# A change to a kernel

A Trainium2 kernel in Tile for eight cores. Each change is traced through the code before it is run; then its result is given, and at the end why.

## The inputs

From the reference program:

~~~python
D_MODEL = 1024
BATCH = 1
SEQ = 256
DEPTH = 2
N_A_LAYERS = DEPTH // 2
N_B_LAYERS = DEPTH - N_A_LAYERS
HEAD_DIM = 64
SB_HEADS = D_MODEL // HEAD_DIM
NSA_HEADS = D_MODEL // HEAD_DIM
NSA_KV_GROUPS = 4
NSA_HPG = NSA_HEADS // NSA_KV_GROUPS
CMP_LEN = 32
CMP_STRIDE = 16
CMP_HIDDEN = 256
SEL_LEN = 64
SEL_TOPK = 16
WINDOW = 512
D_FF = 4 * D_MODEL
ROPE_THETA = 500000.0
ROT_DIM = HEAD_DIM // 4
Q_BLOCK = 128
NORM_EPS = 1e-5
NEG = -1e30
FORCED_SCORE = 1e6
kernel_name = "yoco_stickbreaking_nsa_hybrid"
_drawn_inputs = setup_float32
def setup_float32(seed: int = 0) -> dict:
    key = jax.random.key(0)
    ks = jax.random.split(key, 16)
    f32 = jnp.float32
    def w(k, shape, fan_in):
        return jax.random.normal(k, shape, f32) * fan_in ** -0.5
    x = jax.random.normal(ks[0], (BATCH, SEQ, D_MODEL), f32)
    norm_gain = 1.0 + 0.02 * jax.random.normal(ks[1], (DEPTH, 2, D_MODEL), f32)
    sb_w_qkv = w(ks[2], (N_A_LAYERS, D_MODEL, 3 * SB_HEADS * HEAD_DIM), D_MODEL)
    sb_w_o = w(ks[3], (N_A_LAYERS, SB_HEADS * HEAD_DIM, D_MODEL), SB_HEADS * HEAD_DIM)
    kv_norm = 1.0 + 0.02 * jax.random.normal(ks[4], (D_MODEL,), f32)
    nsa_w_kv = w(ks[5], (D_MODEL, 3 * 2 * NSA_KV_GROUPS * HEAD_DIM), D_MODEL)
    cmp_pos = 0.1 * jax.random.normal(ks[6], (2, CMP_LEN, HEAD_DIM), f32)
    cmp_w1 = w(ks[7], (2, CMP_LEN * HEAD_DIM, CMP_HIDDEN), CMP_LEN * HEAD_DIM)
    cmp_w2 = w(ks[8], (2, CMP_HIDDEN, HEAD_DIM), CMP_HIDDEN)
    nsa_w_q = w(ks[9], (N_B_LAYERS, D_MODEL, NSA_HEADS * HEAD_DIM + 3 * NSA_HEADS), D_MODEL)
    nsa_gate_b = 0.1 * jax.random.normal(ks[10], (N_B_LAYERS, 3 * NSA_HEADS), f32)
    nsa_w_o = w(ks[11], (N_B_LAYERS, NSA_HEADS * HEAD_DIM, D_MODEL), NSA_HEADS * HEAD_DIM)
    mlp_w1 = w(ks[12], (DEPTH, D_MODEL, D_FF), D_MODEL)
    mlp_w2 = w(ks[13], (DEPTH, D_FF, D_MODEL), D_FF)
    final_norm = 1.0 + 0.02 * jax.random.normal(ks[14], (D_MODEL,), f32)
    return {"x": x, "norm_gain": norm_gain, "sb_w_qkv": sb_w_qkv, "sb_w_o": sb_w_o,
            "kv_norm": kv_norm, "nsa_w_kv": nsa_w_kv, "cmp_pos": cmp_pos, "cmp_w1": cmp_w1,
            "cmp_w2": cmp_w2, "nsa_w_q": nsa_w_q, "nsa_gate_b": nsa_gate_b, "nsa_w_o": nsa_w_o,
            "mlp_w1": mlp_w1, "mlp_w2": mlp_w2, "final_norm": final_norm}
def setup_float32(seed=0):
    import zlib
    import numpy as np
    out = dict(_drawn_inputs(seed))
    spreads = {}
    factors = {'kv_norm': 8.0, 'cmp_pos': 3.185, 'nsa_gate_b': 6.347, 'final_norm': 2.868}
    for name, (base, spread) in spreads.items():
        noise = np.random.default_rng([zlib.crc32(name.encode()), seed]).standard_normal(out[name].shape)
        drawn = base * np.exp(spread * noise) if base else spread * noise
        out[name] = __import__('jax').numpy.asarray(drawn.astype(out[name].dtype))
    for name, factor in factors.items():
        out[name] = (out[name] * factor).astype(out[name].dtype)
    return out
def setup_inputs():
    return {k: jnp.asarray(v).astype(jnp.bfloat16) for k, v in setup_float32(0).items()}
~~~

## The kernel

This version passes the check below. Parts that the changes do not touch are left out, as marked.

~~~python
import numpy as np
import ml_dtypes
import concourse.bass as bass
from contextlib import ExitStack
from concourse import mybir
BF = mybir.dt.bfloat16
F32 = mybir.dt.float32
AF = mybir.ActivationFunctionType
ALU = mybir.AluOpType
AX = mybir.AxisListType
GROUPS = [list(range(8))]
EPS = 1e-5
NEG = -1e30
ALL = ("core_a", "core_b", "hbm")
def input_shard_spec():
    return {
        "sb_w_o": (None, None, ALL),
        "nsa_w_o": (None, None, ALL),
        "mlp_w1": (None, None, ALL),
        "mlp_w2": (None, ALL, None),
    }
N_START, N_PX, N_ATT, N_WO, N_UP, N_SUM, N_NSA, N_CMP = 3, 0, 2, 4, 0, 0, 0, 3
def const_tables():
# ... lines 24 to 33 left out
    other = (i + 64) % 128
# ... lines 35 to 37 left out
    m_cmp_q = np.concatenate([m_cmp[:128], m_cmp[128:]], axis=1)
# ... lines 39 to 60 left out
    for p in range(128):
        d = p % 64
        if d < 16:
            cos[p] = np.cos(ang[d % 8])
            sin[p] = np.sin(ang[d % 8]) * (1.0 if d < 8 else -1.0)
    some = np.ones((128, 2))
    some[:, 0] = i >= 31
    same = np.where(i[:, None] % 16 == i[None, :] % 16, 1.0, 0.0)
    return tables, np.concatenate([cos, sin, some], axis=1).astype(np.float32), same.astype(np.float32)
def kernel(tc, ins, outs):
    with ExitStack() as es:
        es.enter_context(tc.manual_schedule())
        build(es, tc, ins, outs[0])
def build(es, tc, ins, out):
    nc = tc.nc
    tables, f32_np, same_np = const_tables()
    W = es.enter_context(tc.sbuf_pool(name="weights", bufs=1))
    S = es.enter_context(tc.sbuf_pool(name="state", bufs=1))
    T = es.enter_context(tc.sbuf_pool(name="temps", bufs=2))
    P = es.enter_context(tc.psum_pool(name="psum", bufs=1))
    def one(name):
        return P.tile([128, 512], F32, tag="one", name=name, bufs=3)
    def two(name):
        return P.tile([128, 2, 512], F32, tag="two", name=name, bufs=2)
    mm = nc.tensor.matmul
    act = nc.scalar.activation
    dve = nc.vector
    pool = nc.gpsimd
    def halves(name, shape, dtype=BF):
        return [S.tile(shape, dtype, name=f"{name}_{t}") for t in range(2)]
    o_all = [halves(f"o_all{l}", [128, 8, 128]) for l in range(2)]
    h_all = [halves(f"h_all{l}", [128, 8, 128]) for l in range(3)]
    s_all = [S.tile([128, 8, 2], F32, name=f"s_all{l}") for l in range(3)]
    y_all = [halves(f"y_all{l}", [128, 8, 128]) for l in range(2)]
    f_all = halves("f_all", [128, 8, 128])
    shared = [t[:] for pair in (*o_all, *h_all, *y_all, s_all, f_all) for t in pair]
    cc = es.enter_context(tc.collective(replica_groups=GROUPS, shared_outs=shared, sems=19))
    sems = iter(cc.sems)
    def gather(dst, src, pat="R p f -> S p R f", **sizes):
        sem = next(sems)
        inc = cc.remote_dma_broadcast_einops(dst, src, remote_sem=sem, repeat=pat, sizes=sizes or None)
        cc.wait_inc(sem, inc, acquire=[dst])
    def a2a(dst, src, pat="R P S F -> S P R F"):
        sem = next(sems)
        inc = cc.remote_dma_broadcast_einops(dst, src, remote_sem=sem, rearrange=pat)
        cc.wait_inc(sem, inc, acquire=[dst])
    gate = [None]
    def dma(dst, src, eng=None):
        i = (eng or nc.sync).dma_start(out=dst, in_=src)
        if gate[0] is not None and eng is None:
            tc.add_manual_dep(
                i.ins, gate[0].ins.name,
                mybir.DependencyInfo(mybir.DependencyClass.Sync, mybir.DependencyReason.DATA),
                reason="keep bulk loads behind the exchange")
            gate[0] = None
        return i
    x_nat = halves("x_nat", [128, 1024])
    xv = ins["x"][0].rearrange("(t p) d -> p t d", p=128)
    C = {}
    cbt = {}
    for name, (a, where) in tables.items():
        cbt[name] = (W.tile(list(a.shape), BF, name="cb_" + name), nc.inline_tensor(a, name="tab_" + name))
        for key, (lo, hi) in where.items():
            C[key] = cbt[name][0][:, lo:hi]
    rows = W.tile([32, 128], BF, name="rows")
    rows2 = W.tile([40, 128], BF, name="rows2")
    rows3 = W.tile([8, 128], BF, name="rows3")
    w_qk = [W.tile([128, 4, 128], BF, name=f"w_qk{i}") for i in range(4)]
    w_v = [W.tile([128, 4, 128], BF, name=f"w_v{h}") for h in range(2)]
    qkv_v = ins["sb_w_qkv"][0].rearrange("(k p) (j c) -> p k j c", p=128, j=3)
    x_sl = S.tile([128, 2, 128], BF, name="x_sl")
    w_o = [W.tile([128, 8, 128], BF, name=f"w_o{l}") for l in range(2)]
    w_1 = [[W.tile([128, 2, 512], BF, name=f"w_1{l}{h}") for h in range(4)] for l in range(2)]
    w_2 = [[W.tile([128, 1024], BF, name=f"w_2{l}{h}") for h in range(4)] for l in range(2)]
    w_kv = [W.tile([128, 8, 128], BF, name=f"w_kv{s}") for s in range(2)]
    w_vv = [W.tile([128, 4, 128], BF, name=f"w_vv{h}") for h in range(2)]
    w_q = [W.tile([128, 4, 128], BF, name=f"w_q{h}") for h in range(2)]
    w_g = W.tile([128, 8, 48], BF, name="w_g")
    w_c1 = [[W.tile([128, 4, 256], BF, name=f"w_c1{c}{i}") for i in range(4)] for c in range(2)]
    w_c2 = W.tile([128, 2, 2, 64], BF, name="w_c2")
    w_c2k = W.tile([128, 2, 2, 64], BF, name="w_c2k")
    gate_b = W.tile([128, 48], BF, name="gate_b")
    cf = W.tile([128, f32_np.shape[1]], F32, name="cf")
    c_f32 = nc.inline_tensor(f32_np, name="tab_f32")
    same = W.tile([128, 128], F32, name="same")
    c_same = nc.inline_tensor(same_np, name="tab_same")
    dma(x_nat[0][:], xv[:, 0, :])
    dma(rows[:], ins["norm_gain"].rearrange("l j (k p) -> (l j k) p", p=128), nc.scalar)
    dma(x_nat[1][:], xv[:, 1, :], nc.scalar)
    pid = nc.sync.partition_id()
    pid_dve = nc.vector.partition_id()
    grp = pid // 2
    nc.scalar.preload_act_table_set("natural_log_exp_and_others")
    def load_wo(l, src):
        dma(w_o[l][:], src.rearrange("(p k) c -> p k c", p=128))
    def load_w1(l, h):
        dma(w_1[l][h][:], ins["mlp_w1"][l].rearrange("(k p) f -> p k f", p=128)[:, 2 * h:2 * h + 2, :])
    def load_w2(l, h):
        dma(w_2[l][h][:], ins["mlp_w2"][l].rearrange("(k p) f -> p k f", p=128)[:, h, :])
    kvv = ins["nsa_w_kv"].rearrange("(k p) (j g d) -> p k j g d", p=128, j=6, g=4)
    def load_kv(slot):
        s, half = divmod(slot, 2)
        jc = (0, 1, 2, 4, 3, 5)[slot]
        src = kvv[:, :, jc, bass.ds(grp, 1), :].squeeze(2)
        cols = slice(half * 64, (half + 1) * 64)
        if s < 2:
            dma(w_kv[s][:, :, cols], src)
        else:
            for h in range(2):
                dma(w_vv[h][:, :, cols], src[:, 4 * h:4 * h + 4, :])
    nqv = ins["nsa_w_q"][0].rearrange("(k p) c -> p k c", p=128)
    c1v = ins["cmp_w1"].rearrange("c (j p) e -> c p j e", p=128)
    def load_c1(h, c):
        dma(w_c1[c][h][:], c1v[c, :, 4 * h:4 * h + 4, :])
# ... lines 175 to 190 left out
    fill_w = S.tile([128, 512], BF, name="fill_w")
    dve.memset(fill_w[:], 0.0)
    fill_p = P.tile([128, 512], F32, tag="fill", name="fill_p", bufs=1)
    def warm(n):
        for _ in range(n):
            mm(fill_p[:], fill_w[:, 0:128], fill_w[:], start=True, stop=True)
    EYE = S.tile([128, 128], BF, name="eye")[:]
    eye32 = S.tile([128, 128], F32, name="eye32")
# ... lines 199 to 202 left out
    C["m_keyrow"] = S.tile([128, 128], BF, name="m_keyrow")[:]
    C["m_qrow"] = S.tile([128, 128], BF, name="m_qrow")[:]
    C["swap"] = S.tile([128, 128], BF, name="swap")[:]
    eps_t = S.tile([128, 1], F32, name="eps_t")
    pool.memset(eps_t[:], EPS)
    eighth_t = S.tile([128, 1], F32, name="eighth_t")
    pool.memset(eighth_t[:], float(np.log(0.125)))
    ones = S.tile([128, 128], BF, name="ones")
    pool.memset(ones[:], 1.0)
    neg_ones = S.tile([128, 128], BF, name="neg_ones")
    pool.memset(neg_ones[:], -1.0)
    va = S.tile([128, 2, 2, 65], BF, name="va")
    pool.memset(va[:], 1.0)
    vcm = S.tile([15, 65], BF, name="vcm")
# ... lines 217 to 228 left out
    g_col = S.tile([128, 40], F32, name="g_col")
    kd = [S.tile([128, 288 + c], BF, name=f"kd{c}") for c in range(2)]
    KR, VR = slice(0, 64), slice(64, 128)
    xT = [halves(f"xT{t}", [128, 4, 128]) for t in range(2)]
    ss = S.tile([128, 2], F32, name="ss")
    junk = T.tile([128, 1024], BF, name="junk")
# ... lines 235 to 248 left out
    Rx = S.tile([128, 2, 256], F32, name="Rx")
    def spread_rows(cols, p):
        for t in range(2):
            mm(p[:, t * 128:(t + 1) * 128], cols[:, t:t + 1].to_broadcast([128, 128]), eye32[:], start=True, stop=True)
    pqk = [one(f"pqk{t}") for t in range(2)]
    warm(N_PX)
    def qk_part(i, t):
        half, j = divmod(i, 2)
        for k in range(4):
            mm(pqk[t][:, j * 128:(j + 1) * 128], w_qk[i][:, k, :], xT[t][half][:, k, :],
               start=i == 0 and k == 0, stop=i == 3 and k == 3)
    prx = one("prx")
    spread_rows(ss, prx)
    lnx = S.tile([128, 256], F32, name="lnx")
# ... lines 263 to 265 left out
    rx = S.tile([128, 2], F32, name="rx")
# ... lines 267 to 290 left out
    for i in range(3):
        shape = [128, 2, 128] if i == 0 else [128, 256]
        for lst, nm_, dt in ((zc, "zc", F32), (ez, "ez", F32), (lz, "lz", F32), (sp, "sp", BF), (at, "at", BF)):
            lst.append(S.tile(shape, dt, name=f"{nm_}{i}"))
# ... lines 295 to 309 left out
    def attend(t, h):
        r = slice(64 * h, 64 * h + 64)
        for s in range(t + 1):
            a = at[0][:, h, :] if t == 0 else at[1 + h][:, s * 128:(s + 1) * 128]
            mm(po[t][r, 0, 0:128], v_sb[s][:, r], a, start=s == 0, stop=s == t)
    for i in range(3):
# ... lines 316 to 321 left out
        else:
            z, p = z1[i - 1], sp[i]
            for s in range(2):
                mm(z[:, s * 128:(s + 1) * 128], C["tri_neg"], p[:, s * 128:(s + 1) * 128], start=False, stop=False,
                   skip_group_check=True)
            mm(z[:, 0:128], neg_ones[:], p[:, 128:256], start=False, stop=True, skip_group_check=True)
        act(at[i][:], zs[i], AF.Exp)
        if i == 1:
            for h in range(2):
                attend(0, h)
    dve.tensor_copy(o_sb[0][:], po[0][:, 0, 0:128])
    gather(o_all[0][0][:], o_sb[0][:], "R (p k) f -> S (R p) k f", k=8)
    for h in range(2):
        attend(1, h)
    gate[0] = dve.tensor_copy(o_sb[1][:], po[1][:, 0, 0:128])
    gather(o_all[0][1][:], o_sb[1][:], "R (p k) f -> S (R p) k f", k=8)
    load_w2(0, 1)
    def fold(eng, w, col):
        g = g_col[:, col:col + 1]
        if eng is act:
            act(w, w, AF.Copy, scale=g)
        else:
            dve.tensor_scalar(w, w, g, None, op0=ALU.mult)
    def fold_w1(l, at_col):
        for k in range(8):
            fold(act if k // 2 == 3 else dve, w_1[l][k // 2][:, k % 2, :], at_col + k)
    fold_w1(0, 8)
    def send_sums(l, hs):
        sqs = halves(f"sqs{l}", [128, 128])
        ps = two(f"ps{l}")
        for t in range(2):
            act(sqs[t][:], hs[t][:], AF.Square)
            mm(ps[:, 0, t:t + 1], sqs[t][:], ones[:, 0:1], start=True, stop=True)
        s = S.tile([128, 2], F32, name=f"sums{l}")
        act(s[:], ps[:, 0, 0:2], AF.Copy)
        gather(s_all[l][:], s[:])
    def log_ms(l):
        tot = S.tile([128, 2], F32, name=f"tot{l}")
        dve.reduce_sum(tot[:], s_all[l][:].rearrange("p r t -> p t r"), axis=AX.X)
        lg = S.tile([128, 2], F32, name=f"lg{l}")
        act(lg[:], tot[:], AF.Ln, scale=1.0 / 1024, bias=eps_t[:])
        return lg
    def out_proj(l, src_all, res, hs, hres, dst):
        ph = [one(f"ph{l}{t}") for t in range(2)]
        ev = None
        for t in range(2):
            if res is None:
                mm(ph[t][:, 0:128], x_sl[:, t, :], EYE, start=True, stop=False)
        warm(N_WO)
        for t in range(2):
            for k in range(8):
                mm(ph[t][:, 0:128], w_o[l][:, k, :], src_all[t][:, k, :], start=res is not None and k == 0, stop=k == 7)
            if res is None:
                ev = dve.tensor_copy(hs[t][:], ph[t][:, 0:128])
            else:
                ev = dve.tensor_add(hs[t][:], ph[t][:, 0:128], res[t][:])
            gather(dst[t][:], hs[t][:])
        if hres is not None:
            for t in range(2):
                dve.tensor_copy(hres[t][:], ph[t][:, 0:128])
        return ev
    res1 = halves("res1", [128, 128], F32)
    hs1 = halves("hs1", [128, 128])
    gate[0] = out_proj(0, o_all[0], None, hs1, res1, h_all[0])
    send_sums(0, hs1)
    load_w2(0, 2)
# ... lines 388 to 400 left out
    g_bf = S.tile([128, 40], BF, name="g_bf")
    dve.tensor_copy(g_bf[:], g_col[:])
    def mlp(l, H, between):
        warm(N_UP)
        a = [S.tile([128, 4, 128], BF, name=f"a_up{l}{t}") for t in range(2)]
        r2c = S.tile([128, 2], F32, name=f"r2c{l}")
        for t in range(2):
            for b in range(2):
# ... lines 409 to 413 left out
                u = T.tile([128, 256], F32, name="u")
# ... lines 415 to 421 left out
        ev = None
        for t in range(2):
# ... lines 424 to 439 left out
            else:
                a2a(y_all[1][t][:].rearrange("p a b -> p (a b)"), y[t][:], "R (S p) f -> S (R p) f")
        return ev
    def fold_kv(s):
        if s == 0:
            for k in range(8):
                fold(dve, w_kv[0][:, k, :], 32 + k)
        else:
            for k in range(0, 8, 2):
                pool.tensor_mul(w_kv[1][:, k:k + 2, :], w_kv[1][:, k:k + 2, :],
                                g_bf[:, 32 + k:34 + k].unsqueeze(2).to_broadcast([128, 2, 128]))
    mlp(0, h_all[0], fold_kv)
    for h in range(2):
# ... lines 453 to 455 left out
    res2 = halves("res2", [128, 128], F32)
    psm = [one(f"psm{t}") for t in range(2)]
    warm(N_SUM)
    for t in range(2):
        for k in range(8):
            mm(psm[t][:, 0:128], y_all[0][t][:, k, :], EYE, start=k == 0, stop=k == 7)
        ev = dve.tensor_add(hs2[t][:], psm[t][:, 0:128], res1[t][:])
        gather(h_all[1][t][:], hs2[t][:])
        gate[0] = ev
        if t == 0:
            load_c1(0, 0)
            warm(3)
    for t in range(2):
        dve.tensor_add(res2[t][:], psm[t][:, 0:128], res1[t][:])
    dma(w_g[:], nqv[:, :, 1024:1072])
    for i in range(1, 8):
        load_c1(i // 2, i % 2)
    dma(w_c2[:], ins["cmp_w2"].rearrange("c (m p) d -> p c m d", p=128))
    load_wo(1, ins["nsa_w_o"][0])
    dma(cbt["e"][0][:], cbt["e"][1][:, :])
    dma(same[:], c_same[:, :])
    for h in range(4):
        load_w1(1, h)
    for h in range(4):
        load_w2(1, h)
    for k in range(4, 8):
        fold(dve, w_vv[1][:, k - 4, :], 32 + k)
    H = h_all[1]
    warm(N_NSA)
    warm(1)
    pKQ = [one(f"pKQ{t}") for t in range(2)]
    pC = one("pC")
    m1 = S.tile([128, 2, 256], BF, name="m1")
    m2 = S.tile([128, 2, 256], BF, name="m2")
    for t in range(2):
        tk = slice(t * 128, (t + 1) * 128)
        for k in range(8):
            mm(pKQ[t][:, 0:128], w_kv[1][:, k, :], H[t][:, k, :], start=k == 0, stop=k == 7)
        if t == 0:
            send_sums(1, hs2)
            for k in range(4):
                fold(act, w_vv[0][:, k, :], 32 + k)
            pool.tensor_mul(w_g[:], w_g[:], g_bf[:, 16:24].unsqueeze(2).to_broadcast([128, 8, 48]))
        for k in range(8):
            mm(pKQ[t][:, 128:256], w_q[k // 4][:, k % 4, :], H[t][:, k, :], start=k == 0, stop=k == 7)
        for m, lo in ((m1, 0), (m2, 256)):
            dve.tensor_mul(m[:, :, tk], pKQ[t][:, 0:256].rearrange("p (a c) -> p a c", a=2),
                           cf[:, lo + t * 128:lo + t * 128 + 128].unsqueeze(1).to_broadcast([128, 2, 128]))
        if t == 0:
            lg = log_ms(1)
            rcol = S.tile([128, 2], F32, name="rcol")
            act(rcol[:], lg[:], AF.Exp, scale=-0.5)
    def kv_part(t):
        for k in range(8):
            mm(pC[:, t * 128:(t + 1) * 128], w_kv[0][:, k, :], H[t][:, k, :], start=k == 0, stop=k == 7)
    kv_part(0)
    pr = two("pr")
    spread_rows(rcol, pr[:, 0, :])
    RR = S.tile([128, 2, 256], F32, name="RR")
    act(RR[:, 0, :], pr[:, 0, 0:256], AF.Copy)
    act(RR[:, 1, :], pr[:, 0, 0:256], AF.Copy, scale=0.125)
    prt = two("prt")
    kq = "p a c -> p (a c)"
    mm(prt[:, 0, :], EYE, m1[:].rearrange(kq), start=True, stop=False)
    mm(prt[:, 0, :], C["perm"], m2[:].rearrange(kq), start=False, stop=True)
    mm(prt[:, 1, 0:256], C["swap"], m1[:, 0, :], start=True, stop=False)
    mm(prt[:, 1, 0:256], C["pswap"], m2[:, 0, :], start=False, stop=True)
    kv_part(1)
    rot = S.tile([128, 2, 256], BF, name="rot")
    kswap = S.tile([128, 256], BF, name="kswap")
    qc = S.tile([128, 256], BF, name="qc")
    krot, qrot = rot[:, 0, :], rot[:, 1, :]
    def qc_part(t):
        dve.tensor_mul(qc[:, t * 128:(t + 1) * 128], pKQ[t][:, 128:256], RR[:, 1, t * 128:(t + 1) * 128])
    qc_part(0)
    dve.tensor_mul(rot[:].rearrange(kq), prt[:, 0, :], RR[:].rearrange(kq))
    dve.tensor_mul(kswap[:], prt[:, 1, 0:256], RR[:, 0, :])
    dve.tensor_mul(kd[0][KR, 0:256], pC[KR, 0:256], RR[KR, 0, :])
    dve.tensor_mul(kd[1][VR, 0:256], pC[VR, 0:256], RR[VR, 0, :])
    act(kd[0][VR, 0:255], kd[0][KR, 1:256], AF.Copy)
    pool.tensor_copy(kd[1][KR, 1:257], kd[1][VR, 0:256])
    qc_part(1)
    pVG = one("pVG")
    def vg_part(t):
        for k in range(8):
            mm(pVG[:, t * 256:t * 256 + 128], H[t][:, k, :], w_vv[k // 4][:, k % 4, :], start=k == 0, stop=k == 7)
        for k in range(8):
            mm(pVG[:, t * 256 + 128:t * 256 + 176], H[t][:, k, :], w_g[:, k, :], start=k == 0, stop=k == 7)
    vg_part(0)
    ge = S.tile([128, 2, 48], F32, name="ge")
    def gates():
        for t in range(2):
            act(va[:, t, :, 0:64], pVG[:, t * 256:t * 256 + 128].rearrange("p (b d) -> p b d", b=2), AF.Copy,
                scale=rcol[:, t:t + 1])
        gx = S.tile([128, 2, 48], F32, name="gx")
        for t in range(2):
            dve.scalar_tensor_tensor(gx[:, t, :], pVG[:, t * 256 + 128:t * 256 + 176], rcol[:, t:t + 1], gate_b[:],
                                     op0=ALU.mult, op1=ALU.add)
        dve.tensor_scalar(gx[:], gx[:], -1.0, 80.0, op0=ALU.mult, op1=ALU.min)
        act(ge[:], gx[:], AF.Exp)
        act(ge[:], ge[:], AF.Ln, bias=1.0)
        act(ge[:], ge[:], AF.Exp, scale=-1.0)
        pool.tensor_scalar(ge[:, 0, 0:16], ge[:, 0, 0:16], cf[:, 512:513], None, op0=ALU.mult)
    for d in range(2):
        pool.tensor_copy(w_c2k[:, :, d, :], w_c2[:, 0, :, :])
    def hidden(ph, piece, c):
        for jj in range(4):
            at_ = 2 * (4 * piece + jj) + c
            for m in range(2):
                mm(ph[c][:, m * 32:m * 32 + 17], w_c1[c][piece][:, jj, m * 128:(m + 1) * 128],
                   kd[c][:, at_:at_ + 257:16], start=piece == 0 and jj == 0 and m == 0,
                   stop=piece == 3 and jj == 3 and m == 1)
    rr = [slice(64 * h, 64 * h + 64) for h in range(2)]
    def keys(g):
        return kswap if g else krot
    nm = []
    def scores(b):
        pS = two("pS")
        for h in range(2):
            mm(pS[:, h, 0:128], EYE, C["m_qrow"], start=True, stop=False)
            mm(pS[:, h, 256:384], EYE, C["m_qrow"], start=False, stop=False)
        for h in range(2):
            mm(pS[:, h, 0:128], qrot[rr[h], 0:128], keys(b)[rr[h], 0:128], start=False, stop=False)
            for s in range(2):
                mm(pS[:, h, 128 + s * 128:256 + s * 128], qrot[rr[h], 128:256],
                   keys(b)[rr[h], s * 128:(s + 1) * 128], start=False, stop=s == 1)
        mx = T.tile([128, 2, 3], F32, name="mx")
        dve.reduce_max(mx[:], pS[:, :, 0:384].rearrange("p h (s k) -> p h s k", s=3), axis=AX.X)
        n = T.tile([128, 2, 2], BF, name="nm")
        dve.tensor_max(mx[:, :, 1:2], mx[:, :, 1:2], mx[:, :, 2:3])
        dve.tensor_scalar(n[:], mx[:, :, 0:2], -1.0, None, op0=ALU.mult)
        nm.append(n)
    pT = []
    def probs(b):
        n = nm[b]
        pX = two("pX")
        for h in range(2):
            mm(pX[:, h, 0:128], EYE, C["m_keyrow"], start=True, stop=False)
            mm(pX[:, h, 256:384], EYE, C["m_keyrow"], start=False, stop=False)
        for h in range(2):
            for t in range(2):
                mm(pX[:, h, t * 128:(t + 1) * 128], keys(b)[rr[h], 0:128], qrot[rr[h], t * 128:(t + 1) * 128],
                   start=False, stop=False)
            mm(pX[:, h, 256:384], keys(b)[rr[h], 128:256], qrot[rr[h], 128:256], start=False, stop=False)
        for h in range(2):
            mm(pX[:, h, 0:128], n[:, h, 0:1].to_broadcast([128, 128]), EYE, start=False, stop=False)
            mm(pX[:, h, 128:256], n[:, h, 1:2].to_broadcast([128, 128]), EYE, start=False, stop=False)
            mm(pX[:, h, 256:384], n[:, h, 1:2].to_broadcast([128, 128]), EYE, start=False, stop=True)
        e = S.tile([128, 2, 384], BF, name=f"pT{b}")
        act(e[:], pX[:, :, 0:384], AF.Exp)
        pT.append(e)
    ph = [one(f"phid{c}") for c in range(2)]
    scores(0)
    scores(1)
    vg_part(1)
    gates()
    for piece in range(4):
        for c in range(2):
            hidden(ph, piece, c)
    hx = S.tile([128, 2, 2, 15], F32, name="hx")
    hy = S.tile([128, 2, 2, 15], F32, name="hy")
    he = S.tile([128, 2, 2, 15], F32, name="he")
    hid = S.tile([128, 2, 2, 15], BF, name="hid")
    k0 = 2.0 * float(np.sqrt(2.0 / np.pi))
    k1 = k0 * 0.044715
    low = float(min(r.real for r in np.roots([k1, 0.0, k0, 80.0]) if abs(r.imag) < 1e-9))
    cm = [(c, m) for m in range(2) for c in range(2)]
    for c, m in cm:
        dve.tensor_scalar(hx[:, c, m, :], ph[c][:, m * 32:m * 32 + 15], ph[c][:, m * 32 + 16:m * 32 + 17], low,
                          op0=ALU.add, op1=ALU.max)
    dve.tensor_mul(hy[:], hx[:], hx[:])
    dve.scalar_tensor_tensor(hy[:], hy[:], k0 / k1, hx[:], op0=ALU.add, op1=ALU.mult)
    act(he[:], hy[:], AF.Exp, scale=-k1)
    probs(0)
    probs(1)
    dve.tensor_scalar(he[:], he[:], 1.0, None, op0=ALU.add)
    dve.reciprocal(he[:], he[:])
    dve.tensor_mul(hid[:], he[:], hx[:])
    warm(N_CMP)
    pkc = one("pkc")
    for m in range(2):
        mm(pkc[:, 0:15], w_c2k[:, m, :, :].rearrange("p a d -> p (a d)"), hid[:, 0, m, :], start=m == 0, stop=m == 1)
    for m in range(2):
        mm(pkc[0:15, 64:128], hid[:, 1, m, :], w_c2[:, 1, m, :], start=m == 0, stop=m == 1)
    pov = two("pov")
    for t in range(2):
        for g in range(2):
            for h in range(2):
                o = (2 * (h if g == 0 else 1 - h) + h) * 65
                for s in range(t + 1):
                    mm(pov[:, t, o:o + 65], pT[g][:, h, (t + s) * 128:(t + s + 1) * 128],
                       va[:, s, h if g == 0 else 1 - h, :], start=s == 0, stop=s == t)
    kcm = S.tile([128, 15], BF, name="kcm")
    dve.tensor_copy(kcm[:], pkc[:, 0:15])
    act(vcm[:, 0:64], pkc[0:15, 64:128], AF.Copy)
    pSc = [one(f"pSc{h}") for h in range(2)]
    for h in range(2):
        for t in range(2):
            mm(pSc[h][:, t * 16:t * 16 + 15], EYE, C["m_cmp_q"][:, t * 15:(t + 1) * 15], start=t == 0, stop=False)
    for t in range(2):
        for h in range(2):
            mm(pSc[h][:, t * 16:t * 16 + 15], qc[rr[h], t * 128:(t + 1) * 128], kcm[rr[h], :], start=False, stop=t == 1)
    mxc = S.tile([128, 2, 2], F32, name="mxc")
    nmc = S.tile([128, 2, 2], BF, name="nmc")
    for h in range(2):
        dve.reduce_max(mxc[:, h, :], pSc[h][:, 0:32].rearrange("p (s k) -> p s k", s=2)[:, :, 0:15], axis=AX.X)
    dve.tensor_scalar(nmc[:], mxc[:], -1.0, None, op0=ALU.mult)
    pXc = two("pXc")
    for h in range(2):
        mm(pXc[0:15, h, 0:256], EYE[0:15, 0:15], C["m_cmp_t"], start=True, stop=False)
    for h in range(2):
        mm(pXc[0:15, h, 0:256], kcm[rr[h], :], qc[rr[h], :], start=False, stop=False)
    for t in range(2):
        for h in range(2):
            mm(pXc[0:15, h, t * 128:(t + 1) * 128], nmc[:, h, t:t + 1].to_broadcast([128, 15]), EYE,
               start=False, stop=t == 1)
    o_sb1 = halves("o_sb1", [128, 128])
    gv = ge[:].rearrange("p t (b h) -> p t b h", b=3)[:, :, :, bass.ds(pid_dve * 2, 2)]
    pv_ = pov[:, :, 0:260].rearrange("p t (b h d) -> p t b h d", b=2, h=2)
    den = S.tile([128, 2, 2, 2], F32, name="den")
    dve.reciprocal(den[:], pv_[:, :, :, :, 64])
    dve.tensor_mul(den[:], den[:], gv[:, :, 1:3, :])
    of = halves("of", [128, 2, 2, 64])
    for t in range(2):
        dve.tensor_mul(of[t][:], pv_[:, t, :, :, 0:64], den[:, t, :, :].unsqueeze(3).to_broadcast([128, 2, 2, 64]))
    pcv = one("pcv")
    pcvv = pcv[:, 0:260].rearrange("p (t h d) -> p t h d", t=2, h=2)
    warm(1)
    pCc = halves("pCc", [15, 2, 128])
    for t in range(2):
        act(pCc[t][:], pXc[0:15, :, t * 128:(t + 1) * 128], AF.Exp)
        for h in range(2):
            mm(pcvv[:, t, h, :], pCc[t][:, h, :], vcm[:], start=True, stop=True)
    warm(1)
    denc = S.tile([128, 2, 2], F32, name="denc")
    dve.reciprocal(denc[:], pcvv[:, :, :, 64])
    dve.tensor_mul(denc[:], denc[:], gv[:, :, 0, :])
    for t in range(2):
        ofc = S.tile([128, 2, 64], BF, name=f"ofc{t}")
        dve.tensor_mul(ofc[:], pcvv[:, t, :, 0:64], denc[:, t, :].unsqueeze(2).to_broadcast([128, 2, 64]))
        oT = one(f"oT{t}")
        for b in range(2):
            mm(oT[:, 0:128], of[t][:, b, :, :].rearrange("p h d -> p (h d)"), EYE, start=b == 0, stop=False)
        mm(oT[:, 0:128], ofc[:].rearrange("p h d -> p (h d)"), EYE, start=False, stop=True)
        act(o_sb1[t][:], oT[:, 0:128], AF.Copy)
        gather(o_all[1][t][:], o_sb1[t][:], "R (p k) f -> S (R p) k f", k=8)
    fold_w1(1, 24)
    hs3 = halves("hs3", [128, 128])
    out_proj(1, o_all[1], res2, hs3, None, h_all[2])
    send_sums(2, hs3)
    H = h_all[2]
    def between1(t):
        dve.tensor_copy(hz[t][:].rearrange("p (k c) -> p k c", c=144)[:, :, 0:16], H[t][:, :, bass.ds(pid_dve * 16, 16)])
    mlp(1, H, between1)
    g_fin = S.tile([128, 128], F32, name="g_fin")
    pgf = two("pgf")
    mm(pgf[:, 0, 0:128], C["spread"][0:8, :], rows3[:], start=True, stop=True)
    act(g_fin[:], pgf[:, 0, 0:128], AF.Copy)
    fin = [one(f"fin{t}") for t in range(2)]
    for t in range(2):
        for k in range(8):
            mm(fin[t][:, 0:128], hz[t][:, k * 128:(k + 1) * 128], EYE, start=k == 0, stop=False)
    fj = halves("fj", [128, 128], F32)
    fss = halves("fss", [128, 1], F32)
    fs = halves("fs", [128, 1], F32)
    fo = halves("fo", [128, 128])
    for t in range(2):
        ya = y_all[1][t][:].rearrange("p a b -> p (a b)")
        for e in range(8):
            mm(fin[t][:, 0:128], C["place"][:, 112 - 16 * e:240 - 16 * e], ya[:, e * 128:(e + 1) * 128],
               start=False, stop=e == 7)
    pf = [two(f"pf{t}") for t in range(2)]
    for t in range(2):
        act(fj[t][:], fin[t][:, 0:128], AF.Square, accum_out=fss[t][:])
        mm(pf[t][:, 0, 0:1], same[:], fss[t][:], start=True, stop=True)
    for t in range(2):
        act(fs[t][:], pf[t][:, 0, 0:1], AF.Ln, scale=1.0 / 1024, bias=eps_t[:])
# ... lines 733 to 738 left out
~~~

## The check

Each version is built for the chip and then run in the instruction-level simulator with its race detector on. The run must end, and the outputs must be finite and agree with the reference within bounds. A version can fail by a data race, a semaphore race, a deadlock, NaN or inf, wrong values, a read of memory that it has not written, or a refusal by the build. The simulator fills memory that was never written with NaN and refuses most reads of bytes that still belong to an earlier tile. Tile gives a tile its slot at its first write; tiles of one tag take their slots in the order in which the code first writes them, while other ready work may be reordered; a deadlock over slots is found when the kernel is built.

## Change 1, to the kernel above

~~~diff
--- before.py
+++ after.py
@@ -90,7 +90,8 @@
         return [S.tile(shape, dtype, name=f"{name}_{t}") for t in range(2)]
     o_all = [halves(f"o_all{l}", [128, 8, 128]) for l in range(2)]
     h_all = [halves(f"h_all{l}", [128, 8, 128]) for l in range(3)]
-    s_all = [S.tile([128, 8, 2], F32, name=f"s_all{l}") for l in range(3)]
+    s_all = [S.tile([8, 256], BF, name="s_all1") if l == 1 else S.tile([128, 8, 2], F32, name=f"s_all{l}")
+             for l in range(3)]
     y_all = [halves(f"y_all{l}", [128, 8, 128]) for l in range(2)]
     f_all = halves("f_all", [128, 8, 128])
     shared = [t[:] for pair in (*o_all, *h_all, *y_all, s_all, f_all) for t in pair]
@@ -138,7 +139,7 @@
     w_g = W.tile([128, 8, 48], BF, name="w_g")
     w_c1 = [[W.tile([128, 4, 256], BF, name=f"w_c1{c}{i}") for i in range(4)] for c in range(2)]
     w_c2 = W.tile([128, 2, 2, 64], BF, name="w_c2")
-    w_c2k = W.tile([128, 2, 2, 64], BF, name="w_c2k")
+    w_ck = S.tile([128, 2, 128], BF, name="w_ck")
     gate_b = W.tile([128, 48], BF, name="gate_b")
     cf = W.tile([128, f32_np.shape[1]], F32, name="cf")
     c_f32 = nc.inline_tensor(f32_np, name="tab_f32")
@@ -351,10 +352,18 @@
         ps = two(f"ps{l}")
         for t in range(2):
             act(sqs[t][:], hs[t][:], AF.Square)
-            mm(ps[:, 0, t:t + 1], sqs[t][:], ones[:, 0:1], start=True, stop=True)
-        s = S.tile([128, 2], F32, name=f"sums{l}")
-        act(s[:], ps[:, 0, 0:2], AF.Copy)
-        gather(s_all[l][:], s[:])
+            if l == 1:
+                mm(ps[0:1, 0, t * 128:(t + 1) * 128], ones[:, 0:1], sqs[t][:], start=True, stop=True)
+            else:
+                mm(ps[:, 0, t:t + 1], sqs[t][:], ones[:, 0:1], start=True, stop=True)
+        if l == 1:
+            s = S.tile([1, 256], BF, name="sums1")
+            act(s[:], ps[0:1, 0, 0:256], AF.Copy)
+            gather(s_all[l][:], s[:], "R p f -> S (R p) f")
+        else:
+            s = S.tile([128, 2], F32, name=f"sums{l}")
+            act(s[:], ps[:, 0, 0:2], AF.Copy)
+            gather(s_all[l][:], s[:])
     def log_ms(l):
         tot = S.tile([128, 2], F32, name=f"tot{l}")
         dve.reduce_sum(tot[:], s_all[l][:].rearrange("p r t -> p t r"), axis=AX.X)
@@ -467,17 +476,17 @@
             warm(3)
     for t in range(2):
         dve.tensor_add(res2[t][:], psm[t][:, 0:128], res1[t][:])
-    dma(w_g[:], nqv[:, :, 1024:1072])
+    dma(w_c2[:], ins["cmp_w2"].rearrange("c (m p) d -> p c m d", p=128))
     for i in range(1, 8):
         load_c1(i // 2, i % 2)
-    dma(w_c2[:], ins["cmp_w2"].rearrange("c (m p) d -> p c m d", p=128))
+        if i == 3:
+            dma(w_g[:], nqv[:, :, 1024:1072])
     load_wo(1, ins["nsa_w_o"][0])
     dma(cbt["e"][0][:], cbt["e"][1][:, :])
     dma(same[:], c_same[:, :])
     for h in range(4):
         load_w1(1, h)
-    for h in range(4):
-        load_w2(1, h)
+    load_w2(1, 0)
     for k in range(4, 8):
         fold(dve, w_vv[1][:, k - 4, :], 32 + k)
     H = h_all[1]
@@ -495,76 +504,82 @@
             send_sums(1, hs2)
             for k in range(4):
                 fold(act, w_vv[0][:, k, :], 32 + k)
-            pool.tensor_mul(w_g[:], w_g[:], g_bf[:, 16:24].unsqueeze(2).to_broadcast([128, 8, 48]))
         for k in range(8):
             mm(pKQ[t][:, 128:256], w_q[k // 4][:, k % 4, :], H[t][:, k, :], start=k == 0, stop=k == 7)
-        for m, lo in ((m1, 0), (m2, 256)):
+        for m, at_ in ((m1, 0), (m2, 256)):
             dve.tensor_mul(m[:, :, tk], pKQ[t][:, 0:256].rearrange("p (a c) -> p a c", a=2),
-                           cf[:, lo + t * 128:lo + t * 128 + 128].unsqueeze(1).to_broadcast([128, 2, 128]))
-        if t == 0:
-            lg = log_ms(1)
-            rcol = S.tile([128, 2], F32, name="rcol")
-            act(rcol[:], lg[:], AF.Exp, scale=-0.5)
+                           cf[:, at_ + t * 128:at_ + t * 128 + 128].unsqueeze(1).to_broadcast([128, 2, 128]))
     def kv_part(t):
         for k in range(8):
             mm(pC[:, t * 128:(t + 1) * 128], w_kv[0][:, k, :], H[t][:, k, :], start=k == 0, stop=k == 7)
+    q_raw = S.tile([128, 256], F32, name="q_raw")
+    k_raw = S.tile([128, 256], F32, name="k_raw")
+    def q_part(t):
+        act(q_raw[:, t * 128:(t + 1) * 128], pKQ[t][:, 128:256], AF.Copy)
+    pr = two("pr")
+    mm(pr[:, 0, 0:256], ones[0:8, :], s_all[1][:], start=True, stop=True)
+    for t in range(2):
+        mm(pr[:, 1, t:t + 1], s_all[1][:, t * 128:(t + 1) * 128], ones[0:8, 0:1], start=True, stop=True)
+    q_part(0)
+    lgr = S.tile([128, 256], F32, name="lgr")
+    RR = S.tile([128, 2, 256], F32, name="RR")
+    act(lgr[:], pr[:, 0, 0:256], AF.Ln, scale=1.0 / 1024, bias=eps_t[:])
+    act(RR[:, 0, :], lgr[:], AF.Exp, scale=-0.5)
+    act(RR[:, 1, :], lgr[:], AF.Exp, scale=-0.5, bias=eighth_t[:])
+    q_part(1)
+    rcol = S.tile([128, 2], F32, name="rcol")
+    act(rcol[:], pr[:, 1, 0:2], AF.Ln, scale=1.0 / 1024, bias=eps_t[:])
+    act(rcol[:], rcol[:], AF.Exp, scale=-0.5)
     kv_part(0)
-    pr = two("pr")
-    spread_rows(rcol, pr[:, 0, :])
-    RR = S.tile([128, 2, 256], F32, name="RR")
-    act(RR[:, 0, :], pr[:, 0, 0:256], AF.Copy)
-    act(RR[:, 1, :], pr[:, 0, 0:256], AF.Copy, scale=0.125)
+    pVG = one("pVG")
+    def v_part(t):
+        for k in range(8):
+            mm(pVG[:, t * 256:t * 256 + 128], H[t][:, k, :], w_vv[k // 4][:, k % 4, :], start=k == 0, stop=k == 7)
+    def g_part(t):
+        for k in range(8):
+            mm(pVG[:, t * 256 + 128:t * 256 + 176], H[t][:, k, :], w_g[:, k, :], start=k == 0, stop=k == 7)
+    v_part(0)
     prt = two("prt")
     kq = "p a c -> p (a c)"
     mm(prt[:, 0, :], EYE, m1[:].rearrange(kq), start=True, stop=False)
     mm(prt[:, 0, :], C["perm"], m2[:].rearrange(kq), start=False, stop=True)
+    kv_part(1)
     mm(prt[:, 1, 0:256], C["swap"], m1[:, 0, :], start=True, stop=False)
     mm(prt[:, 1, 0:256], C["pswap"], m2[:, 0, :], start=False, stop=True)
-    kv_part(1)
     rot = S.tile([128, 2, 256], BF, name="rot")
     kswap = S.tile([128, 256], BF, name="kswap")
     qc = S.tile([128, 256], BF, name="qc")
     krot, qrot = rot[:, 0, :], rot[:, 1, :]
-    def qc_part(t):
-        dve.tensor_mul(qc[:, t * 128:(t + 1) * 128], pKQ[t][:, 128:256], RR[:, 1, t * 128:(t + 1) * 128])
-    qc_part(0)
+    pool.tensor_mul(qc[:], q_raw[:], RR[:, 1, :])
     dve.tensor_mul(rot[:].rearrange(kq), prt[:, 0, :], RR[:].rearrange(kq))
-    dve.tensor_mul(kswap[:], prt[:, 1, 0:256], RR[:, 0, :])
+    act(k_raw[:], prt[:, 1, 0:256], AF.Copy)
+    pool.tensor_mul(kswap[:], k_raw[:], RR[:, 0, :])
     dve.tensor_mul(kd[0][KR, 0:256], pC[KR, 0:256], RR[KR, 0, :])
     dve.tensor_mul(kd[1][VR, 0:256], pC[VR, 0:256], RR[VR, 0, :])
-    act(kd[0][VR, 0:255], kd[0][KR, 1:256], AF.Copy)
-    pool.tensor_copy(kd[1][KR, 1:257], kd[1][VR, 0:256])
-    qc_part(1)
-    pVG = one("pVG")
-    def vg_part(t):
-        for k in range(8):
-            mm(pVG[:, t * 256:t * 256 + 128], H[t][:, k, :], w_vv[k // 4][:, k % 4, :], start=k == 0, stop=k == 7)
-        for k in range(8):
-            mm(pVG[:, t * 256 + 128:t * 256 + 176], H[t][:, k, :], w_g[:, k, :], start=k == 0, stop=k == 7)
-    vg_part(0)
+    dve.tensor_copy(kd[0][VR, 0:255], kd[0][KR, 1:256])
+    dve.tensor_copy(kd[1][KR, 1:257], kd[1][VR, 0:256])
     ge = S.tile([128, 2, 48], F32, name="ge")
-    def gates():
+    gx = S.tile([128, 2, 48], F32, name="gx")
+    def values():
         for t in range(2):
             act(va[:, t, :, 0:64], pVG[:, t * 256:t * 256 + 128].rearrange("p (b d) -> p b d", b=2), AF.Copy,
                 scale=rcol[:, t:t + 1])
-        gx = S.tile([128, 2, 48], F32, name="gx")
-        for t in range(2):
-            dve.scalar_tensor_tensor(gx[:, t, :], pVG[:, t * 256 + 128:t * 256 + 176], rcol[:, t:t + 1], gate_b[:],
-                                     op0=ALU.mult, op1=ALU.add)
-        dve.tensor_scalar(gx[:], gx[:], -1.0, 80.0, op0=ALU.mult, op1=ALU.min)
+        for t in range(2):
+            act(gx[:, t, :], pVG[:, t * 256 + 128:t * 256 + 176], AF.Copy, scale=rcol[:, t:t + 1])
+        pool.tensor_add(gx[:], gx[:], gate_b[:].unsqueeze(1).to_broadcast([128, 2, 48]))
+        pool.tensor_scalar(gx[:], gx[:], -1.0, 80.0, op0=ALU.mult, op1=ALU.min)
+    def gates():
         act(ge[:], gx[:], AF.Exp)
         act(ge[:], ge[:], AF.Ln, bias=1.0)
         act(ge[:], ge[:], AF.Exp, scale=-1.0)
         pool.tensor_scalar(ge[:, 0, 0:16], ge[:, 0, 0:16], cf[:, 512:513], None, op0=ALU.mult)
-    for d in range(2):
-        pool.tensor_copy(w_c2k[:, :, d, :], w_c2[:, 0, :, :])
     def hidden(ph, piece, c):
         for jj in range(4):
             at_ = 2 * (4 * piece + jj) + c
             for m in range(2):
-                mm(ph[c][:, m * 32:m * 32 + 17], w_c1[c][piece][:, jj, m * 128:(m + 1) * 128],
-                   kd[c][:, at_:at_ + 257:16], start=piece == 0 and jj == 0 and m == 0,
-                   stop=piece == 3 and jj == 3 and m == 1)
+                mm(ph[:, c, m, 0:17], w_c1[c][piece][:, jj, m * 128:(m + 1) * 128],
+                   kd[c][:, at_:at_ + 257:16], start=piece == 0 and jj == 0 and m == 0 and c == 0,
+                   stop=piece == 3 and jj == 3 and m == 1 and c == 1)
     rr = [slice(64 * h, 64 * h + 64) for h in range(2)]
     def keys(g):
         return kswap if g else krot
@@ -604,39 +619,66 @@
         e = S.tile([128, 2, 384], BF, name=f"pT{b}")
         act(e[:], pX[:, :, 0:384], AF.Exp)
         pT.append(e)
-    ph = [one(f"phid{c}") for c in range(2)]
+    pqw = one("pqw")
+    ph = one("phid")[:, 0:128].rearrange("p (c m w) -> p c m w", c=2, m=2)
+    qw = [S.tile([128, 2, 256], BF, name=f"qw{h}") for h in range(2)]
+    def key_weights():
+        for m in range(2):
+            for h in range(2):
+                mm(pqw[rr[h], m * 128:(m + 1) * 128], w_c2[:, 0, m, :], EYE, start=True, stop=True)
+        act(w_ck[:], pqw[:, 0:256].rearrange("p (m f) -> p m f", m=2), AF.Copy)
+    def query_weights(h):
+        for m in range(2):
+            mm(pqw[:, m * 256:(m + 1) * 256], w_ck[rr[h], m, :], qc[rr[h], :], start=True, stop=True)
+        act(qw[h][:], pqw[:].rearrange("p (m f) -> p m f", m=2), AF.Copy)
+    key_weights()
     scores(0)
+    query_weights(0)
+    pool.tensor_mul(w_g[:], w_g[:], g_bf[:, 16:24].unsqueeze(2).to_broadcast([128, 8, 48]))
     scores(1)
-    vg_part(1)
-    gates()
     for piece in range(4):
         for c in range(2):
             hidden(ph, piece, c)
+        if piece == 1:
+            query_weights(1)
     hx = S.tile([128, 2, 2, 15], F32, name="hx")
     hy = S.tile([128, 2, 2, 15], F32, name="hy")
     he = S.tile([128, 2, 2, 15], F32, name="he")
     hid = S.tile([128, 2, 2, 15], BF, name="hid")
     k0 = 2.0 * float(np.sqrt(2.0 / np.pi))
     k1 = k0 * 0.044715
-    low = float(min(r.real for r in np.roots([k1, 0.0, k0, 80.0]) if abs(r.imag) < 1e-9))
-    cm = [(c, m) for m in range(2) for c in range(2)]
-    for c, m in cm:
-        dve.tensor_scalar(hx[:, c, m, :], ph[c][:, m * 32:m * 32 + 15], ph[c][:, m * 32 + 16:m * 32 + 17], low,
-                          op0=ALU.add, op1=ALU.max)
+    dve.tensor_copy(hy[:, :, :, 0:1], ph[:, :, :, 16:17])
+    dve.tensor_tensor(hx[:], ph[:, :, :, 0:15], hy[:, :, :, 0:1].to_broadcast([128, 2, 2, 15]), op=ALU.add)
     dve.tensor_mul(hy[:], hx[:], hx[:])
     dve.scalar_tensor_tensor(hy[:], hy[:], k0 / k1, hx[:], op0=ALU.add, op1=ALU.mult)
     act(he[:], hy[:], AF.Exp, scale=-k1)
     probs(0)
+    dve.tensor_scalar(he[:], he[:], 1e30, 1.0, op0=ALU.min, op1=ALU.add)
+    dve.tensor_tensor(hid[:], hx[:], he[:], op=ALU.divide)
+    v_part(1)
+    for t in range(2):
+        g_part(t)
+    values()
+    pSc = one("pSc")
+    psc = pSc[:, 0:64].rearrange("p (h t k) -> p h t k", h=2, t=2)
+    for h in range(2):
+        for t in range(2):
+            mm(psc[:, h, t, 0:15], EYE, C["m_cmp_q"][:, t * 15:(t + 1) * 15], start=h == 0 and t == 0, stop=False)
+    for h in range(2):
+        for t in range(2):
+            for m in range(2):
+                mm(psc[:, h, t, 0:15], qw[h][:, m, t * 128:(t + 1) * 128], hid[:, 0, m, :], start=False,
+                   stop=h == 1 and t == 1 and m == 1)
+    mxc = S.tile([128, 2, 2], F32, name="mxc")
+    nmc = S.tile([128, 2, 2], BF, name="nmc")
+    dve.reduce_max(mxc[:], psc[:, :, :, 0:15], axis=AX.X)
+    dve.tensor_scalar(nmc[:], mxc[:], -1.0, None, op0=ALU.mult)
+    pvc = one("pvc")
+    for m in range(2):
+        mm(pvc[0:15, 0:64], hid[:, 1, m, :], w_c2[:, 1, m, :], start=m == 0, stop=m == 1)
+    act(vcm[:, 0:64], pvc[0:15, 0:64], AF.Copy)
+    gates()
     probs(1)
-    dve.tensor_scalar(he[:], he[:], 1.0, None, op0=ALU.add)
-    dve.reciprocal(he[:], he[:])
-    dve.tensor_mul(hid[:], he[:], hx[:])
-    warm(N_CMP)
-    pkc = one("pkc")
-    for m in range(2):
-        mm(pkc[:, 0:15], w_c2k[:, m, :, :].rearrange("p a d -> p (a d)"), hid[:, 0, m, :], start=m == 0, stop=m == 1)
-    for m in range(2):
-        mm(pkc[0:15, 64:128], hid[:, 1, m, :], w_c2[:, 1, m, :], start=m == 0, stop=m == 1)
     pov = two("pov")
     for t in range(2):
         for g in range(2):
@@ -645,26 +687,12 @@
                 for s in range(t + 1):
                     mm(pov[:, t, o:o + 65], pT[g][:, h, (t + s) * 128:(t + s + 1) * 128],
                        va[:, s, h if g == 0 else 1 - h, :], start=s == 0, stop=s == t)
-    kcm = S.tile([128, 15], BF, name="kcm")
-    dve.tensor_copy(kcm[:], pkc[:, 0:15])
-    act(vcm[:, 0:64], pkc[0:15, 64:128], AF.Copy)
-    pSc = [one(f"pSc{h}") for h in range(2)]
-    for h in range(2):
-        for t in range(2):
-            mm(pSc[h][:, t * 16:t * 16 + 15], EYE, C["m_cmp_q"][:, t * 15:(t + 1) * 15], start=t == 0, stop=False)
-    for t in range(2):
-        for h in range(2):
-            mm(pSc[h][:, t * 16:t * 16 + 15], qc[rr[h], t * 128:(t + 1) * 128], kcm[rr[h], :], start=False, stop=t == 1)
-    mxc = S.tile([128, 2, 2], F32, name="mxc")
-    nmc = S.tile([128, 2, 2], BF, name="nmc")
-    for h in range(2):
-        dve.reduce_max(mxc[:, h, :], pSc[h][:, 0:32].rearrange("p (s k) -> p s k", s=2)[:, :, 0:15], axis=AX.X)
-    dve.tensor_scalar(nmc[:], mxc[:], -1.0, None, op0=ALU.mult)
     pXc = two("pXc")
     for h in range(2):
         mm(pXc[0:15, h, 0:256], EYE[0:15, 0:15], C["m_cmp_t"], start=True, stop=False)
     for h in range(2):
-        mm(pXc[0:15, h, 0:256], kcm[rr[h], :], qc[rr[h], :], start=False, stop=False)
+        for m in range(2):
+            mm(pXc[0:15, h, 0:256], hid[:, 0, m, :], qw[h][:, m, :], start=False, stop=False)
     for t in range(2):
         for h in range(2):
             mm(pXc[0:15, h, t * 128:(t + 1) * 128], nmc[:, h, t:t + 1].to_broadcast([128, 15]), EYE,
@@ -697,8 +725,11 @@
         for b in range(2):
             mm(oT[:, 0:128], of[t][:, b, :, :].rearrange("p h d -> p (h d)"), EYE, start=b == 0, stop=False)
         mm(oT[:, 0:128], ofc[:].rearrange("p h d -> p (h d)"), EYE, start=False, stop=True)
-        act(o_sb1[t][:], oT[:, 0:128], AF.Copy)
+        ev = act(o_sb1[t][:], oT[:, 0:128], AF.Copy)
         gather(o_all[1][t][:], o_sb1[t][:], "R (p k) f -> S (R p) k f", k=8)
+    gate[0] = ev
+    for h in range(1, 4):
+        load_w2(1, h)
     fold_w1(1, 24)
     hs3 = halves("hs3", [128, 128])
     out_proj(1, o_all[1], res2, hs3, None, h_all[2])
~~~

### Trace

1. Hunks in order.
 - `s_all1` becomes `[8, 256]` bf16.
 - `w_c2k` becomes `w_ck`.
 - `send_sums(1)` produces a row `[1, 256]` and gathers it to partition R.
 - The `w_g` and `w_c2` loads swap places; three `load_w2(1, h)` move behind a new gate.
 - Norm factors come from two matmul forms into `pr`. New tiles are `q_raw`, `k_raw`, `lgr`; `qc` and `kswap` move to the pool engine.
 - `vg_part` splits; gate arithmetic moves to act and pool.
 - `phid` becomes one tile. `pqw`, `w_ck`, `qw` replace `kcm`.
 - The GELU clamp moves from before the exponential to after it.
 - `pSc` is one tile and `pvc` replaces `pkc`.

2. Sums. `mm(ps[0:1, 0, t * 128:(t + 1) * 128], ones[:, 0:1], sqs[t][:]...)` has stationary [128,1] and moving [128,128], giving [1,128]. Both trips fill columns 0:256, and exactly those are copied. Trip t=1 clears only bits of the bank, as the Trainium skill states for PSUM, so t=0's data survives. The gather `"R p f -> S (R p) f"` with p=1 puts rank R on row R, so eight ranks fill all 8 rows. `cc.wait_inc(sem, inc, acquire=[dst])` orders the read. One semaphore is drawn as before. Rounding eight partial sums to bf16 moves the mean square by a fraction of a percent.

3. Norm factors. `ones[0:8, :]` against `s_all[1]` gives the total on all 128 rows, and `s_all[1][:, t * 128:...]` against `ones[0:8, 0:1]` gives the column form. `RR[:, 1, :]` is exp(-0.5 ln ms + ln 0.125) through `eighth_t`, which equals 0.125 times the norm factor. The two parts of `pr` are different banks. `log_ms(1)` goes together with `rcol`, which is rewritten from `pr[:, 1, 0:2]`. Whether `mlp` has a further use of `s_all[1]` is in lines left out.

4. Tag "one", three slots. Order of first writes: pKQ0, pKQ1, pC, pVG, pqw, phid, pSc, pvc, pcv, oT0, oT1. Does `v_part(0)` deadlock? It needs pKQ0's slot, whose readers are the t=0 multiplies and `q_part(0)`; the latter precedes `lgr` on act and needs only finished matmuls. pqw takes pKQ1's slot after `q_part(1)`, which follows the RR activations that need only `pr`, written earlier on PE. phid follows the `kd` multiplies that read pC. pVG, pqw and phid are then live. pSc needs pqw or phid freed, by the `qw[1]` copy or the `hx` add, both traced earlier. pvc follows similarly, after `values()` or `hx`. No cycle.

5. Tag "two", two slots: ps1, pr, prt, pS0, pS1, pX0, pX1, pov, pXc. pS0 waits for `rcol`, pS1 for `rot` and `k_raw`, pX0 and pX1 for the `reduce_max` reads, pov and pXc for the two probability activations. Each release is emitted before the tile that needs it.

6. Reassociated compression keys. `key_weights` transposes `w_c2[:, 0, m, :]` [128,64] to rows 0:64 and 64:128. `query_weights(h)` contracts 64 rows to [128,256] for m=0 and m=1, filling exactly 512 columns, one bank. The copy between calls separates the row groups h=0 and h=1. `psc` then sums qw·hid over m, equal to qc·(w_c2ᵀ hid). `pXc` uses the same factors transposed, and `nmc` is still [h, t]. Values agree apart from bf16 rounding.

7. Accumulation flags. `ph` starts at piece 0, c 0, jj 0, m 0 and stops at piece 3, c 1, jj 3, m 1, the true first and last trips. Other columns find cleared bits and overwrite. `psc` starts at h=t=0 and stops at h=t=m=1. Columns 15 are never read. Closed.

8. Engine legality. Every pool operand (`q_raw`, `k_raw`, `RR`, `gx`, `gate_b`, `w_g` among them) is in SBUF. `hx` takes one PSUM input, `ph`, and one SBUF input, `hy`, so the rule of one PSUM tensor holds. The `kd` copies on DVE have one input each. The ranges 0:255 and 1:257 are as before.

9. Loads and gates. The `w_c2` load precedes `key_weights`; `w_g` is folded before `g_part`. `gate[0] = ev` waits for the last `o_sb1` activation, whose inputs need none of the held `w_2` loads. No circular wait.

10. GELU range. The old line applied `low`, the root of k1x³+k0x+80, with `op1=ALU.max`, so the exponential's argument stayed at or below 80. Now `hx` is the raw sum, and `act(he[:], hy[:], AF.Exp, scale=-k1)` runs before `1e30, 1.0, op0=ALU.min`. How negative is `hx`? `kv_norm` is multiplied by 8.0 and apparently sits in columns 32+k of `g_col` (its fill is left out); normalised activations with fan-in weights give `kd` a spread near 8, and `cmp_w1`, fan-in scaled, keeps it near 8. With k0 = 1.596 and k1 = 0.0714, x=-10 gives 71.4+16.0 = 87.4; x=-12 gives 123.4+19.2 = 142.6. Float32 overflows above about 88.7, reached near x=-10.1, or 1.3 spreads. Each core has 2·256·15 = 7680 values, so hundreds of them make `he` inf.

11. Does the later `min` close it? For the result, yes: inf becomes 1e30 and hx/1e30 is near zero. It does not close the inf written by the activation itself, which is stored in `he`. The old chain, 1/(1+inf)=0, would also have given the right limit without `low`, and the gates' bound of 80 likewise protects only an intermediate. Those bounds fit a check that counts an inf on the way.

12. Weighing. Slots, groups, ordering and algebra close. What remains is the overflow in `he`, independent of schedule and reached with the given scales. The forecast is an inf found at that exponential, before `ALU.min` can remove it; the remaining doubt is whether a transient inf is refused.

Verdict before the run: it produces NaN or inf (chance of passing: 30 in 100).

### Result

The version produced NaN or inf.

~~~text
concourse.bass_interp.WorkerFailure: Worker process crashed during simulation: 1 (exit code 1), 2 (exit code 1), 3 (exit code 1), 4 (exit code 1), 5 (exit code 1), 6 (exit code 1), 7 (exit code 1), 8 (exit code 1)
Worker 1 raised bass_rust.NonfiniteError: dt.float32@hy_951_set:[[60, 128], [1, 60]]_acted has 765 nonfinite elements, 9.9609375%
(The other workers' errors are in this exception's `raised`, and on stderr.)
~~~

## Trying a fix

Step 10 found it: `act(he[:], hy[:], AF.Exp, scale=-k1)` overflows. In worker 1's line, `hy` is the activation's input, and 765 nonfinite elements of 128·60 = 7680 are its 9.9609375%. The bound must precede the exponential; the later `1e30` minimum is too late.

~~~diff
--- before.py
+++ after.py
@@ -652,4 +652,5 @@
     dve.tensor_mul(hy[:], hx[:], hx[:])
     dve.scalar_tensor_tensor(hy[:], hy[:], k0 / k1, hx[:], op0=ALU.add, op1=ALU.mult)
+    dve.tensor_scalar(hy[:], hy[:], -80.0 / k1, None, op0=ALU.max)
     act(he[:], hy[:], AF.Exp, scale=-k1)
     probs(0)
~~~

With `hy` at least -80/k1, the exponential's argument is at most 80 and `he` at most about 5.5e34, which is finite; `ALU.min` then still caps it at 1e30. The tail of `hid` stays near zero. The line works in place on an SBUF tile and adds no tile or slot. The remaining risk lies in steps the stopped run never reached: the reassociated scores, the divide, the later gates and loads. Their algebra and flags hold on recount. Chance of passing: 82 in 100.

The patched version stopped with an error in the simulator.

~~~text
concourse.bass_interp.WorkerFailure: Worker process crashed during simulation: 1 (exit code 1), 2 (exit code 1), 3 (exit code 1), 4 (exit code 1), 5 (exit code 1), 6 (exit code 1), 7 (exit code 1), 8 (exit code 1)
Worker 1 raised NotImplementedError: DVE TensorTensor wait:S[DVE_88]>=84 out=[dt.bfloat16@hid_953_set:[[60, 128], [1, 60]]] in=[dt.float32@hx_950_set:[[60, 128], [1, 60]], dt.float32@he_952_set:[[60, 128], [1, 60]]] op=AluOpType.divide  update:S[DVE_88]++1 layer=timed_kernel: divide has no VectorE implementation on trn2 (neuron-cc rejects it); use GpSimd
(The other workers' errors are in this exception's `raised`, and on stderr.)
~~~

### A second try, on top of the first

The first fault is gone: the run passed the exponential and its nonfinite check, and a second fault that it hid now shows. Worker 1's line names a DVE TensorTensor with output `hid`, inputs `hx` and `he`, and `op=AluOpType.divide`, and says that divide has no VectorE implementation on trn2. Change 1 brought it in with `dve.tensor_tensor(hid[:], hx[:], he[:], op=ALU.divide)`, replacing a reciprocal and a multiplication. Step 8 of the trace checked operand memories there, not this operation. No other printed line uses `ALU.divide`. The repair has to give hx/he by supported operations. The message offers GpSimd, but `dve.reciprocal` and `dve.tensor_mul` already served these tiles in the version that passed. After the cap `he` lies between 1 and 1e30, so its reciprocal is finite and at least 1e-30, a normal float32.

~~~diff
--- before.py
+++ after.py
@@ -656,5 +656,6 @@
     probs(0)
     dve.tensor_scalar(he[:], he[:], 1e30, 1.0, op0=ALU.min, op1=ALU.add)
-    dve.tensor_tensor(hid[:], hx[:], he[:], op=ALU.divide)
+    dve.reciprocal(he[:], he[:])
+    dve.tensor_mul(hid[:], he[:], hx[:])
     v_part(1)
     for t in range(2):
~~~

Both replacement operations ran on these tiles in the passing kernel, and `he` has no other reader, so overwriting it is safe. The quotient differs only by float32 rounding before the bf16 store. No tile or slot is added. What remains unproved lies after `hid`: the reassociated scores, `values()` on act and pool, the later `gates()` and the gated `load_w2` calls. Their engines, flags and tag order hold on recount, so passing is likely. Chance of passing: 84 in 100.

The patched version passed the check.

The passing run confirms that the bound on `hy` and the two operations for hx/he satisfy the check; nothing was run on a chip. The divide is cured; the bound on `hy` only meets the checker's objection to an inf on the way. Given up are the bound solely after the exponential and the single divide. The second try's "Step 8 of the trace checked operand memories there" is wrong: step 8 treats the `hx` add and never takes up the divide line.

## Why change 1 failed

The rule that decides the first fault comes from the message: the checker inspects the activation's own result, before any later instruction bounds it. Before the change, `low` with `op1=ALU.max` kept the exponential's argument at or below 80.

The second rule comes from the second message: VectorE has no divide on trn2, and neuron-cc rejects one. Before the change, `dve.reciprocal` followed by `dve.tensor_mul` formed the quotient, so no divide was needed.

On a chip an inf from the exponential would become 1e30 at the next line and `hid` would be right to bf16, so to the inf only the checker objects (not run). The divide is a separate matter, since by the message the compiler refuses it.

The trace in hindsight. The forecast was right, and by the real cause of the first failure. Step 10 decided it with the overflow near -10.1, and step 11 with the point that the later `min` leaves the activation's own inf. Step 10's "87.4" and "142.6" recompute to about 87.3 and 142.5 (k1 = 0.07135); the threshold is unaffected. Step 1's "swap places" is inexact: `w_c2` now loads before the loop, but `w_g` loads inside it after `i == 3`, not at the old place of `w_c2`.

Step 10's spread of 8 rested on a guess about the fill of `g_col`, which is left out. The result supports it: a normal spread of 8 puts about 10.4% of values below -10.06, against 9.96% reported. The doubt left in step 12, whether a transient inf is refused, is settled: it is.

The trace named no second fault, and one was there. Step 8 asked which memories the operands are in, but not whether VectorE has the operation `ALU.divide`, so step 12's "What remains is the overflow in `he`" is false.

To carry over. When a clamp moves from an exponential's input to its output, compute the largest argument that the inputs reach and ask whether the checker inspects the exponential's own result; a later `min` cannot hide an overflow there. When a change also swaps an operation, such as a reciprocal and a multiplication for a divide, ask whether the engine has it.
